# A change to a kernel

A Trainium2 kernel in raw Bass. Each change is traced through the code before it is run; then its result is given, and at the end why.

## The inputs

From the reference program:

~~~python
D_MODEL = 2048
BATCH = 1
SEQ = 256
DEPTH = 2
HEAD_DIM = 64
A_Q_HEADS = D_MODEL // (2 * HEAD_DIM)
A_KV_HEADS = 2
A_WINDOW = 128
B_HEADS = D_MODEL // (2 * HEAD_DIM)
C_HEADS = D_MODEL // HEAD_DIM
C_PAIRS = ((128, 1), (512, 4), (2048, 16))
BLOCK = 128
D_FF = ((8 * D_MODEL // 3 + 255) // 256) * 256
N_EVEN = (DEPTH + 1) // 2
N_ODD = DEPTH // 2
EVEN_IN = (A_Q_HEADS + 2 * A_KV_HEADS + 3 * B_HEADS) * HEAD_DIM
EVEN_OUT = (A_Q_HEADS + B_HEADS) * HEAD_DIM
ODD_IN = 3 * C_HEADS * HEAD_DIM
ODD_OUT = C_HEADS * HEAD_DIM
RMS_EPS = 1e-6
kernel_name = 'hybrid_swa_sink_stickbreak_dilated'
_drawn_inputs = setup_inputs
def setup_inputs(seed: int = 0) -> dict:
    key = jax.random.key(seed)
    ks = jax.random.split(key, 15)
    def normal(k, shape, scale):
        return jax.random.normal(k, shape, jnp.float32) * scale
    out_scale = (2.0 * DEPTH) ** -0.5
    return {
        'x': normal(ks[0], (BATCH, SEQ, D_MODEL), 1.0),
        'attn_norm': 1.0 + normal(ks[1], (DEPTH, D_MODEL), 0.1),
        'ffn_norm': 1.0 + normal(ks[2], (DEPTH, D_MODEL), 0.1),
        'even_w_in': normal(ks[3], (N_EVEN, D_MODEL, EVEN_IN), D_MODEL ** -0.5),
        'even_q_norm': 1.0 + normal(ks[4], (N_EVEN, HEAD_DIM), 0.1),
        'even_k_norm': 1.0 + normal(ks[5], (N_EVEN, HEAD_DIM), 0.1),
        'even_sinks': normal(ks[6], (N_EVEN, A_Q_HEADS), 0.5),
        'even_w_out': normal(ks[7], (N_EVEN, EVEN_OUT, D_MODEL), EVEN_OUT ** -0.5 * out_scale),
        'odd_w_in': normal(ks[8], (N_ODD, D_MODEL, ODD_IN), D_MODEL ** -0.5),
        'odd_q_norm': 1.0 + normal(ks[9], (N_ODD, HEAD_DIM), 0.1),
        'odd_k_norm': 1.0 + normal(ks[10], (N_ODD, HEAD_DIM), 0.1),
        'odd_w_out': normal(ks[11], (N_ODD, ODD_OUT, D_MODEL), ODD_OUT ** -0.5 * out_scale),
        'ffn_w_gate': normal(ks[12], (DEPTH, D_MODEL, D_FF), D_MODEL ** -0.5),
        'ffn_w_up': normal(ks[13], (DEPTH, D_MODEL, D_FF), D_MODEL ** -0.5),
        'ffn_w_down': normal(ks[14], (DEPTH, D_FF, D_MODEL), D_FF ** -0.5 * out_scale),
    }
def setup_inputs(seed=0):
    import zlib
    import numpy as np
    out = dict(_drawn_inputs(seed))
    spreads = {}
    factors = {'even_q_norm': 6.21,
     'even_k_norm': 5.646,
     'even_sinks': 23.683,
     'odd_q_norm': 4.162,
     'odd_k_norm': 4.096}
    for name, (base, spread) in spreads.items():
        noise = np.random.default_rng([zlib.crc32(name.encode()), seed]).standard_normal(out[name].shape)
        drawn = base * np.exp(spread * noise) if base else spread * noise
        out[name] = __import__('jax').numpy.asarray(drawn.astype(out[name].dtype))
    for name, factor in factors.items():
        out[name] = (out[name] * factor).astype(out[name].dtype)
    return out
~~~

## The kernel

This version passes the check below. Parts that the changes do not touch are left out, as marked.

~~~python
from contextlib import ExitStack, contextmanager
import numpy as np
import concourse.bass as bass
from concourse import mybir
F32 = mybir.dt.float32
F32R = mybir.dt.float32r
ALU = mybir.AluOpType
ACT = mybir.ActivationFunctionType
AX_X = mybir.AxisListType.X
P = 128
HD = 64
GROUP = 8
NB = 512
CHUNK = 4 * NB
HALF = CHUNK // 2
RAW = 4
SPLIT = 4
AHEAD = 3
EPS = 1e-6
NEG = -1e30
PLAIN_Q, PLAIN_K = -1, -2
S384 = 3 * P
PAIRS = GROUP // 2
FOUR = (0, 1, 2, 3)
GROUPS_A = ((4, 7, 10, 13, 16, 19, 22, 25, 28, 31, 34), (0, 1, 2, 3, None, 4, 5, 6, 7))
FIRST_B = ((38, 41, 44, 47, 50, 53), FOUR)
SLOTS24 = ((1, 5, 9, 13, 17, 21), FOUR)
class Count:
    def __init__(self):
        self.c, self.per, self.i = 0, 0, None
    def past(self, n):
        return self.i is not None or self.c >= n
    def value(self, more=0, unit=1):
        at = (self.c + more) * unit
        return at if self.i is None else self.i * (self.per * unit) + at
    def slot(self, ring, more=0):
        assert self.per % ring == 0
        return (self.c + more) % ring
    def turn(self, ring, more=0, plus=0, unit=1):
        at = ((self.c + more) // ring + plus) * unit
        return at if self.i is None else self.i * (self.per // ring * unit) + at
class Counts:
    def __init__(self):
        self.half = Count()
        self.chunk = Count()
        self.x = Count()
        self.xT = Count()
        self.rms = Count()
        self.norm = Count()
        self.qkT = Count()
        self.pair = Count()
        self.hT = Count()
        self.kt = Count()
        self.sets = [Count(), Count()]
    @contextmanager
    def loop(self, eng, rounds, sets=(0, 0), **per):
        known = {"half": self.half, "chunk": self.chunk, "norm": self.norm, "qkT": self.qkT, "pair": self.pair,
                 "hT": self.hT, "kt": self.kt}
        every = [(v, per.get(k, 0)) for k, v in known.items()] + list(zip(self.sets, sets))
        start = [v.c for v, _ in every]
        with eng.Fori(0, rounds) as i:
            for v, k in every:
                v.i, v.per = (i, k) if k else (None, 0)
            yield i
            for (v, k), c in zip(every, start):
                assert v.c == c + k, (v.c, c, k)
                v.i, v.c, v.per = None, c + rounds * k, 0
def steps_at(slots, k, kind):
    at, pairs = slots
    out = []
    for i, t in enumerate(at):
        qk, mid, pv = (pairs[v] if 0 <= v < len(pairs) else None for v in (i, i - 1, i - 2))
        gone = sum(v is not None for v in pairs[:max(i - 2, 0)])
        if t == k:
            last = [("qk", qk, gone), ("hi", pv, gone)]
            out += [("mid", mid, gone), ("pv", pv, gone)] + (last if kind == "stick" else last[::-1])
        if t + 1 == k:
            out += [("scale", qk, gone), ("lo", pv, gone)]
    return [step for step in out if step[1] is not None]
def make_constants(n_a, n_c):
# ... lines 81 to 88 left out
    parts = {
# ... lines 90 to 96 left out
        "slopes": np.tile(np.concatenate([2.0 ** (-8.0 * np.arange(1, n_a + 1) / n_a),
# ... lines 98 to 102 left out
def decoder_kernel(nc, widths, x_in, attn_norm, ffn_norm, even_w_in, even_q_norm, even_k_norm, even_sinks,
                   even_w_out, odd_w_in, odd_q_norm, odd_k_norm, odd_w_out, w_gate, w_up, w_down,
                   consts, c_mask_in, out):
    _, SEQ, D = x_in.shape
    FF = w_gate.shape[2]
    MT = SEQ // P
    KT = D // P
    JB = D // NB
    FB = FF // NB
    FK = FF // P
    NA = even_sinks.shape[1]
    NC = D // HD
    CG = NC // GROUP
    assert MT == 2 and KT == 16 and JB == 4 and NA == 2 * GROUP and FF % NB == 0
    AQ, AK = NA * HD, 2 * HD
# ... lines 118 to 121 left out
    BIG = ("minus_dist", "a_mask", "b_keep", "b_mask", "tri", "ones")
    CONSTS = len(widths) - 1 - len(BIG) + 8 + 1
    HALVES = 4 + 8 * 8 + 2 * 4 * 8 + 3 * CG * 8 + 2 * (2 * FB * 8 + FK * 2)
    BQ = AQ + 2 * AK
    with ExitStack() as ctx:
        def sb(name, shape, dt, stack=ctx):
            return stack.enter_context(nc.sbuf_tensor(name, shape, dt))
        def sem(name):
            return ctx.enter_context(nc.semaphore(name))
# ... lines 131 to 137 left out
        with ExitStack() as s1:
            stage_hi = sb("stage_hi", [P, 4, SEQ], F32R, s1)
            stage_lo = sb("stage_lo", [P, 4, SEQ], F32R, s1)
            hT = sb("hT", [P, FK, SEQ], F32, s1)
            silu_g = sb("silu_g", [P, MT, NB], F32, s1)
            hid = sb("hid", [P, MT, NB], F32, s1)
        oT_hi = sb("oT_hi", [P, KT, SEQ], F32R)
        oT_lo = sb("oT_lo", [P, KT, SEQ], F32R)
        q_nat = sb("q_nat", [P, MT, NB], F32)
        k_nat = sb("k_nat", [P, MT, NB], F32)
        v_nat = sb("v_nat", [P, MT, NB], F32)
        qT = sb("qT", [P, 4, SEQ], F32)
        kT = sb("kT", [P, 4, SEQ], F32)
        sq = sb("sq", [P, MT, NB], F32)
        s_buf = sb("s_buf", [P, 2, S384], F32)
        p_buf = sb("p_buf", [P, 2, S384], F32)
        t_buf = sb("t_buf", [P, 2, S384], F32)
        c = {n: sb(n, [P, w], F32) for n, w in widths.items()}
        ident = c["ident"]
        gains = sb("gains", [P, 2 * 2 * KT], F32)
        qk_gain = sb("qk_gain", [P, 4], F32)
        sinks = sb("sinks", [P, NA], F32)
        sumsq = sb("sumsq", [P, MT, JB], F32)
        msq = sb("msq", [P, MT], F32)
# ... lines 162 to 169 left out
        acc = [ctx.enter_context(nc.psum_tensor(f"acc{i}", [P, NB], F32)) for i in range(4)]
        work_all = ctx.enter_context(nc.psum_tensor("work", [P, 4, NB], F32))
        work = [work_all[:, i, :] for i in range(4)]
# ... lines 173 to 182 left out
        acc_free = [sem(f"acc_free{i}") for i in range(2)]
# ... lines 184 to 201 left out
        pt_ready = sem("pt_ready")
        log_ready = sem("log_ready")
        mid_ready = sem("mid_ready")
        o_done = sem("o_done")
        ohi_ready = sem("ohi_ready")
        oT_ready = sem("oT_ready")
        hT_done = sem("hT_done")
        hT_ready = sem("hT_ready")
        shi_ready = sem("shi_ready")
        slo_ready = sem("slo_ready")
        abs_ready = sem("abs_ready")
        exp_ready = sem("exp_ready")
        sum_made = sem("sum_made")
# ... lines 215 to 225 left out
        def xT_banks(j, pair):
            return (work[0:2], work[2:4], acc[0:2])[j % 2 if pair is None else pair]
        def heads_view(t):
            return t.rearrange("p m (h d) -> p (m h) d", d=HD)
        k_dup = k_nat[:, 0, :].rearrange("p (m n) -> p m n", m=MT)
        def score_banks(j, kind):
            b0 = 0 if kind == "soft" else 2 * (j % 2)
            return work_all[:, b0:b0 + 2, 0:S384]
        def out_banks(j, kind):
            b0 = 2 if kind == "soft" else 2 * (j % 2)
            return work_all[:, b0:b0 + 2, S384:NB]
        def both(t):
            return t.unsqueeze(1).broadcast_to([P, 2, S384])
        def taken_out(eng, n):
            for free, taken in zip(acc_free, n.sets):
                if taken.past(1):
                    eng.wait_ge(free, taken.value())
        def walk(eng, e):
# ... lines 244 to 246 left out
            def half(**what):
                e.half(**what)
                n.half.c += 1
            def evacuate(dst, acc_set):
                e.evacuate(dst, acc_set)
                n.sets[acc_set].c += 1
            def xT(gain, j, needs=None, pair=None):
                e.xT(gain, j, needs, pair)
                n.xT.c += 1
            def norm_b(t):
                e.norm_b(t)
                n.norm.c += 1
            def qkT(src, dst, gain):
                e.qkT(src, dst, gain)
                n.qkT.c += 1
            def attend(slots, k, kind, kt0, layer_c=None, kv=None):
                for what, j, gone in steps_at(slots, k, kind):
                    e.attend(what, j, gone, kind, kt0, layer_c, kv)
                if k == slots[0][-1] + 1:
                    n.pair.c += sum(v is not None for v in slots[1])
            def block(acc_set, src=(xT_hi, xT_lo), extra=None, first=False, added=None):
                x0 = n.xT.c // JB * JB if n.xT.c % JB else n.xT.c - JB
                for k in range(8):
                    half(src=src, kts=(2 * k, 2 * k + 1), acc_set=acc_set, start=k == 0, stop=k == 7,
                         needs=(xT_ready, x0 + k // 2 + 1) if first else None, added=added)
                    if extra:
                        extra(k)
            def residual(banks):
                e.residual(banks)
                n.x.c += 1
            def down_residual(j, behind=0):
                e.down_residual(j, behind)
                n.x.c += 1
            def rms(step):
                if 0 <= step < JB:
                    e.squares(step)
                if step == JB:
                    e.rms()
                    n.rms.c += 1
# ... lines 286 to 309 left out
            def feed_forward(layer):
                x0 = n.x.c
                def with_gate(k):
                    if k == 1:
                        xT(2 + layer, 3, x0)
                    rms(k - 2)
                block(0, extra=with_gate, first=True, added=x0 - 1)
                e.gate(0)
                n.sets[0].c += 1
                block(1, added=x0)
                e.up(1)
                n.sets[1].c += 1
                def hidden(j):
                    e.hidden(j)
                    n.hT.c += 1
                def ff_block(j, extra=None):
                    block(0, extra=lambda k: hidden(j) if k == 2 else None)
                    e.gate(0)
                    n.sets[0].c += 1
                    block(1, extra=extra)
                    e.up(1)
                    n.sets[1].c += 1
                def stage(kt, slot):
                    e.stage(kt, slot)
                    n.kt.c += 1
                with n.loop(eng, FB - 2, half=16, sets=(1, 1), hT=1) as j:
                    ff_block(j)
                ff_block(FB - 2, lambda k: stage(0, 0) if k == 5 else None)
                def rows(at, tiles=4, start=False):
                    for t in range(tiles):
                        half(down=0, stage=t, start=start and t == 0)
                        if start and t == 0:
                            hidden(FB - 1)
                        stage(at + t + 1, (t + 1) % 4)
                        half(down=1, stage=t, start=start and t == 0)
                rows(0, start=True)
                with n.loop(eng, FK // 4 - 2, half=8, kt=4) as j:
                    rows(j * 4 + 4)
                rows(FK - 4, tiles=2)
                x0 = n.x.c
                stage(FK - 1, 3)
                half(down=0, stage=2, staged_since=1)
# ... lines 352 to 375 left out
            def with_a_queries(k):
                rms(k + 1)
                if k == 3:
                    e.evacuate_kv(1)
                    n.sets[1].c += 1
                if k == 4:
                    norm_a(k_dup)
                if k == 6:
                    norm_b(k_dup)
# ... lines 385 to 424 left out
            def with_queries(k):
                if k == 0:
                    down_residual(3, 1)
                if k == 1:
                    xT(1, 2, x0, pair=1)
                if k == 3:
                    xT(1, 3, x0 + 1, pair=0)
                rms(k - 2)
# ... lines 433 to 442 left out
                def at(t):
                    attend(SLOTS24, t, "soft", g * 4, slope0)
                    if t in (11, 19):
                        norm_a(q_nat if t == 11 else k_nat)
                    if t in (14, 22):
                        norm_b(q_nat if t == 14 else k_nat)
                    if t == 21:
                        qkT(q_nat, qT, 2)
# ... lines 451 to 460 left out
            feed_forward(1)
        def nothing(*args, **named):
            return None
        class Steps:
            def __init__(self, begin=nothing, first_split=nothing, half=nothing, evacuate=nothing,
                         evacuate_kv=nothing, xT=nothing, norm_a=nothing, norm_b=nothing, qkT=nothing,
                         attend=nothing, partial=nothing, residual=nothing, down_residual=nothing,
                         squares=nothing, rms=nothing, gate=nothing, up=nothing, hidden=nothing, stage=nothing):
                self.n, self.begin, self.first_split = None, begin, first_split
                self.half, self.evacuate, self.evacuate_kv, self.xT = half, evacuate, evacuate_kv, xT
                self.norm_a, self.norm_b, self.qkT, self.attend = norm_a, norm_b, qkT, attend
                self.partial, self.residual, self.down_residual = partial, residual, down_residual
                self.squares, self.rms = squares, rms
                self.gate, self.up, self.hidden, self.stage = gate, up, hidden, stage
        block = ctx.enter_context(nc.Block())
        @block.sync
        def _(sp):
            n = Counts()
            def chunk(src, tiles=None):
                if n.chunk.past(RAW):
                    sp.wait_ge(lo_ready, n.chunk.value(1 - RAW, unit=2))
                s = n.chunk.slot(RAW)
                dst = raw[:, s, :]
                if tiles:
                    dst = dst.rearrange("p (t n) -> p t n", t=tiles)
                sp.dma_start(dst, src).then_inc(raw_loaded[s], 16)
                n.chunk.c += 1
            def columns(w, cols, which=range(KT // 4)):
                wv = w.rearrange("(c t p) n -> c p t n", t=4, p=P)
                for k in which:
                    chunk(wv[k][:, :, cols], 4)
            def out_projection(w):
                for which in (range(3), [3]):
                    for j in range(JB):
                        columns(w, slice(j * NB, (j + 1) * NB), which)
            def feed_forward(layer):
                with n.loop(sp, FB, chunk=8) as j:
                    columns(w_gate[layer], bass.ds(j * NB, NB))
                    columns(w_up[layer], bass.ds(j * NB, NB))
                with n.loop(sp, FK // 4 - 1, chunk=4) as j:
                    for t in range(4):
                        chunk(w_down[layer][bass.ds(j * (4 * P) + t * P, P), :])
                for t in (FK - 4, FK - 3):
                    chunk(w_down[layer][t * P:(t + 1) * P, :])
                rest = w_down[layer][(FK - 2) * P:, :].rearrange("(t p) n -> p t n", p=P)
                for b in range(2):
                    chunk(rest[:, :, b * HALF:(b + 1) * HALF], 2)
# ... lines 508 to 538 left out
        def _(pool):
            def begin():
                for name in widths:
                    if name not in BIG and name != "ident":
                        pool.dma_start(c[name][:, :],
                                       consts[:, OFF[name]:OFF[name] + widths[name]]).then_inc(const_loaded, 16)
                for col, g in enumerate((even_q_norm, even_k_norm, odd_q_norm, odd_k_norm)):
                    for r in range(2):
                        pool.dma_start(qk_gain[r * HD:(r + 1) * HD, col:col + 1],
                                       g.rearrange("a d -> d a")).then_inc(const_loaded, 16)
                pool.dma_start(sinks[:, :], even_sinks[0:1, :].broadcast_to([P, NA])).then_inc(const_loaded, 16)
                pool.wait_ge(const_loaded, 16 * CONSTS)
            def rms():
                pool.wait_ge(msq_ready, e.n.rms.value(1))
                pool.tensor_tensor(rstd[:, :], msq[:, :], c["half"][:, 0:MT], ALU.pow).then_inc(rstd_ready, 1)
            def norm_b(t):
                pool.wait_ge(hsum_ready, e.n.norm.value(1))
                w = GROUP if t is k_dup else MT * GROUP
                pool.tensor_tensor(hrstd[:, 0:w], hsum[:, 0:w], c["half"][:, 0:w], ALU.pow).then_inc(hrstd_ready, 1)
            e = Steps(begin=begin, rms=rms, norm_b=norm_b)
            walk(pool, e)
        @block.scalar
        def _(act):
            def split(more):
                n = e.n
                if n.half.i is None and n.half.c + more >= HALVES:
                    return
                s, r = n.half.slot(SPLIT, more), n.half.slot(2 * RAW, more)
                act.wait_ge(raw_loaded[r // 2], n.half.turn(2 * RAW, more, plus=1, unit=16))
                if n.half.i is not None or n.half.c + more >= SPLIT:
                    act.wait_ge(half_used, n.half.value(more + 1 - SPLIT))
                act.activation(w_hi[:, s, :], raw[:, r // 2, (r % 2) * HALF:(r % 2 + 1) * HALF],
                               ACT.Copy).then_inc(hi_ready, 1)
            def begin():
                for r, g in ((0, attn_norm), (2 * KT, ffn_norm)):
                    act.dma_start(s_buf[r:r + 2 * KT, 0, 0:P],
                                  g.rearrange("l (t p) -> (l t) p", p=P)).then_inc(gain_loaded, 16)
                act.preload_act_table_set("natural_log_exp_and_others")
                act.wait_ge(gainT_done, 1)
                act.activation(gains[:, :], work[3][:, 0:4 * KT], ACT.Copy).then_inc(gains_ready, 1)
                act.wait_ge(gains_ready, 1)
            def evacuate(dst, acc_set):
                n = e.n
                act.wait_ge(half_used, n.half.value())
                act.wait_ge(rstd_ready, n.rms.value())
                if dst is v_nat:
                    act.wait_ge(o_done, n.pair.value())
                elif n.qkT.past(1):
                    act.wait_ge(qkT_done, n.qkT.value())
                for m in range(MT):
                    last = act.activation(dst[:, m, :], acc[2 * acc_set + m][:, :], ACT.Copy, scale=rstd[:, m:m + 1])
                last.then_inc(acc_free[acc_set], 1)
            def evacuate_kv(acc_set):
                act.wait_ge(half_used, e.n.half.value())
                act.wait_ge(rstd_ready, 1)
                for m in range(MT):
                    for g in range(2):
                        for r in range(2):
                            act.activation(k_dup[:, m, (2 * g + r) * HD:(2 * g + r + 1) * HD],
                                           acc[2 * acc_set + m][:, g * HD:(g + 1) * HD], ACT.Copy,
                                           scale=rstd[:, m:m + 1])
                    last = act.activation(v_nat[:, m, 0:AK], acc[2 * acc_set + m][:, AK:2 * AK], ACT.Copy,
                                          scale=rstd[:, m:m + 1])
                last.then_inc(acc_free[acc_set], 1)
            def xT_high(gain, j, needs, pair):
                act.wait_ge(xT_done, e.n.xT.value(1))
                for t in range(4):
                    kt = 4 * j + t
                    last = act.activation(xT_hi[:, kt, :],
                                          xT_banks(j, pair)[t // 2][:, (t % 2) * SEQ:(t % 2 + 1) * SEQ],
                                          ACT.Copy, scale=gains[:, gain * KT + kt:gain * KT + kt + 1])
                last.then_inc(xhi_ready, 1)
            def squares(j):
                n = e.n
                if n.rms.c == 0:
# ... lines 614 to 616 left out
                if n.rms.c or j:
                    act.wait_ge(sumsq_ready, n.rms.c * JB + j)
                for m in range(MT):
                    waste = (t_buf, p_buf)[m][:, :, :].rearrange("p a b -> p (a b)")[:, 0:NB]
                    last = act.activation(waste, x[:, m, j * NB:(j + 1) * NB], ACT.Square,
                                          accum_out=sumsq[:, m, j:j + 1])
                last.then_inc(sumsq_ready, 1)
            def qkT(src, dst, gain):
                act.wait_ge(qkT_done, e.n.qkT.value(1))
                if e.n.qkT.c == 0 and e.n.qkT.i is None:
                    act.wait_ge(qgain_made, 1)
                banks = work[2:4] if dst is kT else work[0:2]
                if src is k_dup:
                    banks = banks[0:1]
                scale = {PLAIN_Q: HD ** -0.5, PLAIN_K: 1.0}[gain] if gain < 0 else qk_gain[:, gain:gain + 1]
                for b, bank in enumerate(banks):
                    last = act.activation(dst[:, 2 * b:2 * b + 2, :].rearrange("p a b -> p (a b)"), bank[:, :],
                                          ACT.Copy, scale=scale)
                last.then_inc(qkT_ready, 1)
            def attend(what, j, gone, kind, kt0, slope, kv):
                n = e.n
                pair = n.pair.value(j + 1)
                before = n.pair.value(j) if n.pair.past(1) or j else None
                if what == "hi":
                    act.wait_ge(o_done, pair)
                    dst = oT_hi[:, bass.ds(kt0 + j, 1), :].rearrange("p a (m q) -> p (a m) q", m=MT)
                    act.activation(dst, out_banks(j, kind), ACT.Copy).then_inc(ohi_ready, 1)
                if (what, kind) == ("mid", "soft"):
                    act.wait_ge(mid_done, pair)
                    if before is not None:
                        act.wait_ge(o_done, before)
                    act.activation(t_buf[:, :, :], work_all[:, 2:4, 0:S384], ACT.Copy).then_inc(pt_ready, 1)
                if (what, kind) == ("mid", "stick"):
                    act.wait_ge(s_ready, pair)
                    act.activation(p_buf[:, :, :], p_buf[:, :, :], ACT.Exp).then_inc(pt_ready, 1)
                if (what, kind) == ("qk", "soft"):
                    act.wait_ge(s_ready, pair)
                    if before is not None:
                        act.wait_ge(mid_done, before)
                    for b in range(2):
                        for m, (lo, hi) in enumerate(((0, P), (P, S384))):
                            last = act.activation(p_buf[:, b, lo:hi], s_buf[:, b, lo:hi], ACT.Exp,
                                                  bias=nmax[:, b, m:m + 1], accum_out=den[:, b, m:m + 1])
                        if kv is not None:
                            at = slope + 2 * j + b
                            last = act.activation(sink_e[:, b, :], nmax[:, b, :], ACT.Exp, bias=sinks[:, at:at + 1])
                    last.then_inc(p_made, 1)
                if (what, kind) == ("qk", "stick"):
                    act.wait_ge(s_done, pair)
                    act.wait_ge(mid_ready, before)
                    k = pair - NA // 2
                    act.activation(s_buf[:, :, :], score_banks(j, kind), ACT.Abs).then_inc(abs_ready, 1)
                    act.wait_ge(abs_ready, k)
                    act.activation(s_buf[:, :, :], s_buf[:, :, :], ACT.Exp, scale=-1.0).then_inc(exp_ready, 1)
                    act.wait_ge(exp_ready, k)
                    act.activation(s_buf[:, :, :], s_buf[:, :, :], ACT.Ln, bias=1.0).then_inc(log_ready, 1)
            def gate(acc_set):
                n = e.n
                act.wait_ge(half_used, n.half.value())
                act.wait_ge(rstd_ready, n.rms.value())
                if n.sets[1].past(1):
                    act.wait_ge(acc_free[1], n.sets[1].value())
                for m in range(MT):
                    last = act.activation(silu_g[:, m, :], acc[2 * acc_set + m][:, :], ACT.Silu,
                                          scale=rstd[:, m:m + 1])
                last.then_inc(acc_free[acc_set], 1)
            def hidden(j):
                act.wait_ge(hT_done, e.n.hT.value(1))
                for b in range(2):
                    last = act.activation(hT[:, bass.ds(j * 4 + 2 * b, 2), :].rearrange("p a b -> p (a b)"),
                                          work[2 + b][:, :], ACT.Copy)
                last.then_inc(hT_ready, 1)
            def stage(kt, t):
                n = e.n
                act.wait_ge(hT_ready, n.hT.value())
                if n.kt.past(4):
                    act.wait_ge(half_used, n.half.value(-4))
                act.activation(stage_hi[:, t, :], hT[:, bass.ds(kt, 1), :].rearrange("p a b -> p (a b)"),
                               ACT.Copy).then_inc(shi_ready, 1)
            e = Steps(begin=begin, first_split=split, half=lambda **w: split(AHEAD), evacuate=evacuate,
                      evacuate_kv=evacuate_kv, xT=xT_high, squares=squares, qkT=qkT, attend=attend,
                      gate=gate, hidden=hidden, stage=stage)
            walk(act, e)
        @block.vector
        def _(dve):
            def split(more):
                n = e.n
                if n.half.i is None and n.half.c + more >= HALVES:
                    return
                s, r = n.half.slot(SPLIT, more), n.half.slot(2 * RAW, more)
                dve.wait_ge(hi_ready, n.half.value(more + 1))
                dve.tensor_tensor(w_lo[:, s, :], raw[:, r // 2, (r % 2) * HALF:(r % 2 + 1) * HALF],
                                  w_hi[:, s, :].bitcast(F32), ALU.subtract).then_inc(lo_ready, 1)
            def first_split(k):
                if k < AHEAD - 1:
                    split(k)
            def evacuate_kv(acc_set):
                dve.wait_ge(const_loaded, 16 * CONSTS)
                for col in (0, 2):
                    last = dve.tensor_scalar(qk_gain[:, col:col + 1], qk_gain[:, col:col + 1], HD ** -0.5, None,
                                             ALU.mult)
                last.then_inc(qgain_made, 1)
            def xT_low(gain, j, needs, pair):
                dve.wait_ge(xhi_ready, e.n.xT.value(1))
                for t in range(4):
                    kt = 4 * j + t
                    last = dve.scalar_tensor_tensor(
                        out=xT_lo[:, kt, :], in0=xT_banks(j, pair)[t // 2][:, (t % 2) * SEQ:(t % 2 + 1) * SEQ],
                        scalar=gains[:, gain * KT + kt:gain * KT + kt + 1], in1=xT_hi[:, kt, :].bitcast(F32),
                        op0=ALU.mult, op1=ALU.subtract)
                last.then_inc(xT_ready, 1)
            def rms():
                k = e.n.rms.value(1)
                dve.wait_ge(sumsq_ready, k * JB)
                dve.tensor_reduce(msq[:, :], sumsq[:, :, :], AX_X, ALU.add).then_inc(sum_made, 1)
                dve.wait_ge(sum_made, k)
                dve.tensor_scalar(msq[:, :], msq[:, :], 1.0 / D, EPS, ALU.mult, ALU.add).then_inc(msq_ready, 1)
            def norm_a(t):
                k = e.n.norm.value(1)
                v = heads_view(t)
                w = v.shape[1]
                sqv = sq[:, :, :].rearrange("p m n -> p (m n)")[:, 0:w * HD].rearrange("p (h d) -> p h d", d=HD)
                taken_out(dve, e.n)
                dve.tensor_tensor(sqv, v, v, ALU.mult).then_inc(sq_made, 1)
                dve.wait_ge(sq_made, k)
                dve.tensor_reduce(hsum[:, 0:w], sqv, AX_X, ALU.add).then_inc(hsum_made, 1)
                dve.wait_ge(hsum_made, k)
                dve.tensor_scalar(hsum[:, 0:w], hsum[:, 0:w], 1.0 / HD, EPS, ALU.mult, ALU.add).then_inc(hsum_ready, 1)
            def norm_b(t):
                v = heads_view(t)
                w = v.shape[1]
                dve.wait_ge(hrstd_ready, e.n.norm.value(1))
                dve.tensor_tensor(v, v, hrstd[:, 0:w].unsqueeze(2).broadcast_to([P, w, HD]),
                                  ALU.mult).then_inc(normed, 1)
            def attend(what, j, gone, kind, kt0, slope, kv):
                n = e.n
                pair = n.pair.value(j + 1)
# ... lines 754 to 772 left out
                        last = dve.scalar_tensor_tensor(out=s_buf[:, b, :], in0=c["minus_dist"][:, :],
                                                        scalar=c["slopes"][:, at], in1=work[b][:, 0:S384],
                                                        op0=ALU.mult, op1=ALU.add)
# ... lines 776 to 817 left out
            def partial(banks, j):
                n = e.n
                dve.wait_ge(half_used, n.half.value())
                dve.wait_ge(sumsq_ready, n.rms.value(unit=JB))
                for m in range(MT):
                    xs = x[:, m, j * NB:(j + 1) * NB]
                    last = dve.tensor_tensor(xs, banks[m][:, :], xs, ALU.add)
                last.then_inc(acc_free[j % 2], 1)
            def residual(banks):
                n = e.n
                j = n.x.c % JB
                dve.wait_ge(half_used, n.half.value())
                for s in range(2):
                    dve.wait_ge(acc_free[s], n.sets[s].value())
                for m in range(MT):
                    xs = x[:, m, j * NB:(j + 1) * NB]
                    last = dve.tensor_tensor(xs, banks[m][:, :], xs, ALU.add)
                last.then_inc(x_ready, 1)
            def down_residual(j, behind):
                n = e.n
                final = n.x.c >= 3 * JB
                halves = n.x.c // (2 * JB) * 2 + j // 2
                dve.wait_ge(sumsq_ready, n.rms.value(unit=JB))
                for m in range(MT):
                    at = MT * (j % 2) + m
# ... lines 843 to 851 left out
                    last.then_inc(x_ready, 1)
            def up(acc_set):
                n = e.n
                dve.wait_ge(half_used, n.half.value())
                dve.wait_ge(acc_free[0], n.sets[0].value())
                if n.hT.past(1):
                    dve.wait_ge(hT_done, n.hT.value())
                for m in range(MT):
                    last = dve.scalar_tensor_tensor(out=hid[:, m, :], in0=acc[2 * acc_set + m][:, :],
                                                    scalar=rstd[:, m:m + 1], in1=silu_g[:, m, :],
                                                    op0=ALU.mult, op1=ALU.mult)
                last.then_inc(acc_free[acc_set], 1)
            def stage(kt, t):
                dve.wait_ge(shi_ready, e.n.kt.value(1))
                dve.tensor_tensor(stage_lo[:, t, :], hT[:, bass.ds(kt, 1), :].rearrange("p a b -> p (a b)"),
                                  stage_hi[:, t, :].bitcast(F32), ALU.subtract).then_inc(slo_ready, 1)
            e = Steps(first_split=first_split, half=lambda **w: split(AHEAD - 1), evacuate_kv=evacuate_kv, xT=xT_low,
                      rms=rms, norm_a=norm_a, norm_b=norm_b, attend=attend, partial=partial,
                      residual=residual, down_residual=down_residual, up=up, stage=stage)
            walk(dve, e)
        @block.tensor
        def _(pe):
            def begin():
                pe.wait_ge(gain_loaded, 16 * 3)
                pe.transpose(work[3][:, 0:4 * KT], s_buf[0:4 * KT, 0, 0:P],
                             ident[0:4 * KT, 0:4 * KT]).then_inc(gainT_done, 1)
            def three(out_ps, x_hi, x_lo, wh, wl, start, stop):
                pe.matmul(out_ps, x_hi, wh, start=start, stop=False)
                pe.matmul(out_ps, x_hi, wl, start=False, stop=False)
                return pe.matmul(out_ps, x_lo, wh, start=False, stop=stop)
            def half(src=None, kts=None, acc_set=None, start=False, stop=False, width=NB, needs=None,
                     added=None, down=None, stage=None, staged_since=0):
                n = e.n
                s = n.half.slot(SPLIT)
                pe.wait_ge(lo_ready, n.half.value(1))
                if down is None:
                    if start and n.sets[acc_set].past(1):
                        pe.wait_ge(acc_free[acc_set], n.sets[acc_set].value())
                    if start and added is not None:
                        pe.wait_ge(x_ready, added)
                    if needs is not None:
                        pe.wait_ge(*needs)
                    for a, kt in enumerate(kts):
                        wh, wl = (w[:, s, a * width:(a + 1) * width] for w in (w_hi, w_lo))
                        for m in range(MT):
                            rows = slice(m * P, (m + 1) * P)
                            last = three(acc[2 * acc_set + m][:, 0:width], src[0][:, kt, rows], src[1][:, kt, rows],
                                         wh, wl, start and a == 0, stop and a == len(kts) - 1)
                else:
                    if down == 0:
                        pe.wait_ge(slo_ready, n.kt.value(-staged_since))
                    if start:
                        pe.wait_ge(acc_free[down], n.sets[down].value())
                    for b in (1, 0) if start else (0, 1):
                        if start and (down, b) == (1, 0):
                            pe.wait_ge(hT_ready, n.hT.value())
                        wh, wl = (w[:, s, b * NB:(b + 1) * NB] for w in (w_hi, w_lo))
                        for m in range(MT):
                            rows = slice(m * P, (m + 1) * P)
                            last = three(down_bank[2 * down + b][m][:, :], stage_hi[:, stage, rows],
                                         stage_lo[:, stage, rows], wh, wl, start, stop)
                            if stop and (b, m) != (1, MT - 1):
                                last.then_inc(sums_done, 1)
                last.then_inc(half_used, 1)
            def four_by_two(src, banks, tiles=4):
                for t in range(tiles):
                    for m in range(MT):
                        at = (t % 2) * SEQ + m * P
                        last = pe.transpose(banks[t // 2][:, at:at + P], src(m, t), ident[:, :])
                return last
            def xT(gain, j, needs, pair):
                n = e.n
                if needs is None:
                    pe.wait_ge(x_loaded[j], 32)
                else:
                    pe.wait_ge(x_ready, needs)
                if n.xT.c >= 2:
                    pe.wait_ge(xT_ready, n.xT.c - 1)
                if n.xT.c == 1:
                    pe.wait_ge(gains_ready, 1)
                four_by_two(lambda m, t: x[:, m, (4 * j + t) * P:(4 * j + t + 1) * P],
                            xT_banks(j, pair)).then_inc(xT_done, 1)
            def qkT(src, dst, gain):
                n = e.n
                if gain < 0:
                    taken_out(pe, n)
                else:
                    pe.wait_ge(normed, n.norm.value())
                if dst is kT and n.pair.past(1):
                    pe.wait_ge(oT_ready, n.pair.value())
                banks = work[2:4] if dst is kT else work[0:2]
                four_by_two(lambda m, t: src[:, m, t * P:(t + 1) * P], banks,
                            2 if src is k_dup else 4).then_inc(qkT_done, 1)
            def hidden(j):
                n = e.n
                pe.wait_ge(acc_free[1], n.sets[1].value())
                if n.hT.past(1):
                    pe.wait_ge(hT_ready, n.hT.value())
                four_by_two(lambda m, t: hid[:, m, t * P:(t + 1) * P], work[2:4]).then_inc(hT_done, 1)
            def attend(what, j, gone, kind, kt0, slope, kv):
                n = e.n
                pair = n.pair.value(j + 1)
                rows = [slice(b * HD, (b + 1) * HD) for b in range(2)]
                if what == "pv":
                    pe.wait_ge(pt_ready, pair)
                    if n.pair.past(1) or j:
                        pe.wait_ge(oT_ready, n.pair.value(j))
                    pt, o = t_buf if kind == "soft" else p_buf, out_banks(j, kind)
                    for k, m, first, stop in ((0, 1, True, False), (0, 0, True, True), (1, 1, False, True)):
                        for b in range(2):
                            h = 2 * (j % 4) + b if kv is None else j // 4
                            last = pe.matmul(o[rows[b], m, :], v_nat[:, k, h * HD:(h + 1) * HD],
                                             pt[:, b, (k + m) * P:(k + m + 1) * P], start=first, stop=stop)
                    last.then_inc(o_done, 1)
                if (what, kind) == ("mid", "soft"):
                    pe.wait_ge(mid_ready, pair)
                    if n.pair.past(1) or j:
                        pe.wait_ge(pt_ready, n.pair.value(j))
                    if n.pair.past(1) or gone:
                        pe.wait_ge(oT_ready, n.pair.value(gone))
                    for b in range(2):
                        for k in range(3):
                            last = pe.transpose(work[2 + b][:, k * P:(k + 1) * P], p_buf[:, b, k * P:(k + 1) * P],
                                                ident[:, :])
                    last.then_inc(mid_done, 1)
                if (what, kind) == ("mid", "stick"):
                    pe.wait_ge(mid_ready, pair)
                    pe.wait_ge(oT_ready, n.pair.value(gone))
                    banks = score_banks(j, kind)
                    for b in range(2):
                        pe.matmul(banks[:, b, :], c["tri"][:, :], t_buf[:, b, :], start=False, stop=False,
                                  skip_group_check=True)
                        last = pe.matmul(banks[:, b, P:SEQ], c["ones"][:, :], t_buf[:, b, SEQ:S384], start=False,
                                         stop=True, skip_group_check=True)
                    last.then_inc(mid_done, 1)
                if what == "qk" and j % PAIRS == 0:
                    pe.wait_ge(qkT_ready, n.qkT.value())
                    taken_out(pe, n)
                if (what, kind) == ("qk", "soft"):
                    key = j if kv is None else j // 4
                    for m, (lo, hi) in ((1, (P, S384)), (0, (0, P))):
                        for b in range(2):
                            last = pe.matmul(work[b][:, lo:hi], qT[rows[b], j % 4, m * P:(m + 1) * P],
                                             kT[rows[b], key, 0:hi - lo], start=True, stop=True)
                    last.then_inc(s_done, 1)
                if (what, kind) == ("qk", "stick"):
                    banks = score_banks(j, kind)
                    for b in range(2):
                        pe.matmul(banks[:, b, 0:SEQ], kT[rows[b], j, 0:P], qT[rows[b], j, :], start=True, stop=False,
                                  skip_group_check=True)
                    for b in range(2):
                        last = pe.matmul(banks[:, b, SEQ:S384], kT[rows[b], j, P:SEQ], qT[rows[b], j, P:SEQ],
                                         start=False, stop=False, skip_group_check=True)
                    last.then_inc(s_done, 1)
            e = Steps(begin=begin, half=half, xT=xT, qkT=qkT, hidden=hidden, attend=attend)
            walk(pe, e)
_INS = ['x', 'attn_norm', 'ffn_norm', 'even_w_in', 'even_q_norm', 'even_k_norm', 'even_sinks', 'even_w_out',
        'odd_w_in', 'odd_q_norm', 'odd_k_norm', 'odd_w_out', 'ffn_w_gate', 'ffn_w_up', 'ffn_w_down']
def kernel(**inputs):
    import numpy as _np
    import concourse.bacc as _bacc
# ... lines 1013 to 1017 left out
    for name, a in [(name, inputs[name]) for name in _INS] + [('consts', consts), ('c_mask', c_mask)]:
        a = _np.ascontiguousarray(a)
        arrays[f"in_{name}_dram"] = a
        args.append(nc.dram_tensor(f"in_{name}_dram", a.shape, _mybir.dt.from_np(a.dtype), kind="ExternalInput").ap())
    args.append(nc.dram_tensor("out_0_dram", inputs['x'].shape, _mybir.dt.float32, kind="ExternalOutput").ap())
# ... lines 1023 to 1026 left out
~~~

## The check

Each version is built for the chip and then run in the instruction-level simulator with its race detector on. The run must end, and the outputs must be finite and agree with the reference within bounds. A version can fail by a data race, a semaphore race, a deadlock, NaN or inf, wrong values, a read of memory that it has not written, or a refusal by the build. The simulator fills memory that was never written with NaN and refuses most reads of bytes that still belong to an earlier tile.

## Change 1, to the kernel above

~~~diff
--- before.py
+++ after.py
@@ -4,6 +4,7 @@
 from concourse import mybir
 F32 = mybir.dt.float32
 F32R = mybir.dt.float32r
+U16 = mybir.dt.uint16
 ALU = mybir.AluOpType
 ACT = mybir.ActivationFunctionType
 AX_X = mybir.AxisListType.X
@@ -141,6 +142,8 @@
             hT = sb("hT", [P, FK, SEQ], F32, s1)
             silu_g = sb("silu_g", [P, MT, NB], F32, s1)
             hid = sb("hid", [P, MT, NB], F32, s1)
+            words = sb("words", [P, 2, MT, NB], U16, s1)
+            wordsT = sb("wordsT", [P, 2, 4, SEQ], U16, s1)
         oT_hi = sb("oT_hi", [P, KT, SEQ], F32R)
         oT_lo = sb("oT_lo", [P, KT, SEQ], F32R)
         q_nat = sb("q_nat", [P, MT, NB], F32)
@@ -152,6 +155,7 @@
         s_buf = sb("s_buf", [P, 2, S384], F32)
         p_buf = sb("p_buf", [P, 2, S384], F32)
         t_buf = sb("t_buf", [P, 2, S384], F32)
+        sb("pad", [P, 1024], F32)
         c = {n: sb(n, [P, w], F32) for n, w in widths.items()}
         ident = c["ident"]
         gains = sb("gains", [P, 2 * 2 * KT], F32)
@@ -205,7 +209,8 @@
         o_done = sem("o_done")
         ohi_ready = sem("ohi_ready")
         oT_ready = sem("oT_ready")
-        hT_done = sem("hT_done")
+        words_ready = sem("words_ready")
+        wordsT_loaded = sem("wordsT_loaded")
         hT_ready = sem("hT_ready")
         shi_ready = sem("shi_ready")
         slo_ready = sem("slo_ready")
@@ -319,11 +324,16 @@
                 block(1, added=x0)
                 e.up(1)
                 n.sets[1].c += 1
-                def hidden(j):
-                    e.hidden(j)
-                    n.hT.c += 1
+                def hidden(j, k):
+                    if k == 1:
+                        e.hidden_words()
+                    if k == 3:
+                        e.hidden_turn()
+                    if k == 7:
+                        e.hidden(j)
+                        n.hT.c += 1
                 def ff_block(j, extra=None):
-                    block(0, extra=lambda k: hidden(j) if k == 2 else None)
+                    block(0, extra=lambda k: hidden(j, k))
                     e.gate(0)
                     n.sets[0].c += 1
                     block(1, extra=extra)
@@ -338,10 +348,12 @@
                 def rows(at, tiles=4, start=False):
                     for t in range(tiles):
                         half(down=0, stage=t, start=start and t == 0)
-                        if start and t == 0:
-                            hidden(FB - 1)
+                        if start:
+                            hidden(FB - 1, 2 * t)
                         stage(at + t + 1, (t + 1) % 4)
                         half(down=1, stage=t, start=start and t == 0)
+                        if start:
+                            hidden(FB - 1, 2 * t + 1)
                 rows(0, start=True)
                 with n.loop(eng, FK // 4 - 2, half=8, kt=4) as j:
                     rows(j * 4 + 4)
@@ -465,13 +477,15 @@
             def __init__(self, begin=nothing, first_split=nothing, half=nothing, evacuate=nothing,
                          evacuate_kv=nothing, xT=nothing, norm_a=nothing, norm_b=nothing, qkT=nothing,
                          attend=nothing, partial=nothing, residual=nothing, down_residual=nothing,
-                         squares=nothing, rms=nothing, gate=nothing, up=nothing, hidden=nothing, stage=nothing):
+                         squares=nothing, rms=nothing, gate=nothing, up=nothing, hidden_words=nothing,
+                         hidden_turn=nothing, hidden=nothing, stage=nothing):
                 self.n, self.begin, self.first_split = None, begin, first_split
                 self.half, self.evacuate, self.evacuate_kv, self.xT = half, evacuate, evacuate_kv, xT
                 self.norm_a, self.norm_b, self.qkT, self.attend = norm_a, norm_b, qkT, attend
                 self.partial, self.residual, self.down_residual = partial, residual, down_residual
                 self.squares, self.rms = squares, rms
                 self.gate, self.up, self.hidden, self.stage = gate, up, hidden, stage
+                self.hidden_words, self.hidden_turn = hidden_words, hidden_turn
         block = ctx.enter_context(nc.Block())
         @block.sync
         def _(sp):
@@ -680,12 +694,16 @@
                     last = act.activation(silu_g[:, m, :], acc[2 * acc_set + m][:, :], ACT.Silu,
                                           scale=rstd[:, m:m + 1])
                 last.then_inc(acc_free[acc_set], 1)
-            def hidden(j):
-                act.wait_ge(hT_done, e.n.hT.value(1))
-                for b in range(2):
-                    last = act.activation(hT[:, bass.ds(j * 4 + 2 * b, 2), :].rearrange("p a b -> p (a b)"),
-                                          work[2 + b][:, :], ACT.Copy)
-                last.then_inc(hT_ready, 1)
+            def hidden_turn():
+                n = e.n
+                act.wait_ge(words_ready, n.hT.value(1))
+                if n.hT.past(1):
+                    act.wait_ge(hT_ready, n.hT.value())
+                act.nop(nofuse=True)
+                for w in range(2):
+                    for m in range(MT):
+                        act.dma_start_transpose(wordsT[:, w, :, m * P:(m + 1) * P],
+                                                words[:, w, m, :]).then_inc(wordsT_loaded, 16)
             def stage(kt, t):
                 n = e.n
                 act.wait_ge(hT_ready, n.hT.value())
@@ -695,7 +713,7 @@
                                ACT.Copy).then_inc(shi_ready, 1)
             e = Steps(begin=begin, first_split=split, half=lambda **w: split(AHEAD), evacuate=evacuate,
                       evacuate_kv=evacuate_kv, xT=xT_high, squares=squares, qkT=qkT, attend=attend,
-                      gate=gate, hidden=hidden, stage=stage)
+                      gate=gate, hidden_turn=hidden_turn, stage=stage)
             walk(act, e)
         @block.vector
         def _(dve):
@@ -855,19 +873,37 @@
                 dve.wait_ge(half_used, n.half.value())
                 dve.wait_ge(acc_free[0], n.sets[0].value())
                 if n.hT.past(1):
-                    dve.wait_ge(hT_done, n.hT.value())
+                    dve.wait_ge(words_ready, n.hT.value())
                 for m in range(MT):
                     last = dve.scalar_tensor_tensor(out=hid[:, m, :], in0=acc[2 * acc_set + m][:, :],
                                                     scalar=rstd[:, m:m + 1], in1=silu_g[:, m, :],
                                                     op0=ALU.mult, op1=ALU.mult)
                 last.then_inc(acc_free[acc_set], 1)
+            def hidden_words():
+                n = e.n
+                dve.wait_ge(acc_free[1], n.sets[1].value())
+                if n.hT.past(1):
+                    dve.wait_ge(wordsT_loaded, n.hT.value(unit=4 * 16))
+                pairs = hid[:, :, :].rearrange("p m n -> p (m n)").bitcast(U16).rearrange("p (n w) -> p n w", w=2)
+                for w in range(2):
+                    last = dve.tensor_copy(words[:, w, :, :].rearrange("p m n -> p (m n)"), pairs[:, :, w])
+                last.then_inc(words_ready, 1)
+            def hidden(j):
+                n = e.n
+                dve.wait_ge(wordsT_loaded, n.hT.value(1, unit=4 * 16))
+                pairs = hT[:, bass.ds(j * 4, 4), :].rearrange("p a q -> p (a q)").bitcast(U16)
+                for w in range(2):
+                    last = dve.tensor_copy(pairs.rearrange("p (n w) -> p n w", w=2)[:, :, w],
+                                           wordsT[:, w, :, :].rearrange("p a q -> p (a q)"))
+                last.then_inc(hT_ready, 1)
             def stage(kt, t):
                 dve.wait_ge(shi_ready, e.n.kt.value(1))
                 dve.tensor_tensor(stage_lo[:, t, :], hT[:, bass.ds(kt, 1), :].rearrange("p a b -> p (a b)"),
                                   stage_hi[:, t, :].bitcast(F32), ALU.subtract).then_inc(slo_ready, 1)
             e = Steps(first_split=first_split, half=lambda **w: split(AHEAD - 1), evacuate_kv=evacuate_kv, xT=xT_low,
                       rms=rms, norm_a=norm_a, norm_b=norm_b, attend=attend, partial=partial,
-                      residual=residual, down_residual=down_residual, up=up, stage=stage)
+                      residual=residual, down_residual=down_residual, up=up, hidden_words=hidden_words,
+                      hidden=hidden, stage=stage)
             walk(dve, e)
         @block.tensor
         def _(pe):
@@ -902,9 +938,7 @@
                         pe.wait_ge(slo_ready, n.kt.value(-staged_since))
                     if start:
                         pe.wait_ge(acc_free[down], n.sets[down].value())
-                    for b in (1, 0) if start else (0, 1):
-                        if start and (down, b) == (1, 0):
-                            pe.wait_ge(hT_ready, n.hT.value())
+                    for b in range(2):
                         wh, wl = (w[:, s, b * NB:(b + 1) * NB] for w in (w_hi, w_lo))
                         for m in range(MT):
                             rows = slice(m * P, (m + 1) * P)
@@ -942,12 +976,6 @@
                 banks = work[2:4] if dst is kT else work[0:2]
                 four_by_two(lambda m, t: src[:, m, t * P:(t + 1) * P], banks,
                             2 if src is k_dup else 4).then_inc(qkT_done, 1)
-            def hidden(j):
-                n = e.n
-                pe.wait_ge(acc_free[1], n.sets[1].value())
-                if n.hT.past(1):
-                    pe.wait_ge(hT_ready, n.hT.value())
-                four_by_two(lambda m, t: hid[:, m, t * P:(t + 1) * P], work[2:4]).then_inc(hT_done, 1)
             def attend(what, j, gone, kind, kt0, slope, kv):
                 n = e.n
                 pair = n.pair.value(j + 1)
@@ -1003,7 +1031,7 @@
                         last = pe.matmul(banks[:, b, SEQ:S384], kT[rows[b], j, P:SEQ], qT[rows[b], j, P:SEQ],
                                          start=False, stop=False, skip_group_check=True)
                     last.then_inc(s_done, 1)
-            e = Steps(begin=begin, half=half, xT=xT, qkT=qkT, hidden=hidden, attend=attend)
+            e = Steps(begin=begin, half=half, xT=xT, qkT=qkT, attend=attend)
             walk(pe, e)
 _INS = ['x', 'attn_norm', 'ffn_norm', 'even_w_in', 'even_q_norm', 'even_k_norm', 'even_sinks', 'even_w_out',
         'odd_w_in', 'odd_q_norm', 'odd_k_norm', 'odd_w_out', 'ffn_w_gate', 'ffn_w_up', 'ffn_w_down']
~~~

### Trace

1. The diff, hunk by hunk.
 - `U16` is a new alias.
 - `words` [P,2,2,512] and `wordsT` [P,2,4,256], both u16, join stack `s1`. `pad` [P,1024] F32 joins the outer stack after `t_buf`.
 - `hT_done` goes; `words_ready` and `wordsT_loaded` come.
 - `hidden(j, k)` spreads over k = 1, 3, 7 in `ff_block`. In `rows(0, start=True)` it is called with 2t and 2t+1.
 - `Steps` gets two defaults.
 - ACT: the copy from `work[2:4]` to `hT` goes; four transposing DMAs come.
 - DVE: `up` waits on `words_ready`. `hidden_words` splits `hid` into half-words; `hidden` reassembles `hT`.
 - PE: `hidden` goes, with its waits on `acc_free[1]` and `hT_ready`. The b order at `start`, and the wait there, go too.

2. Space and aliasing. `with ExitStack() as s1` closes before `oT_hi` is made, so the two families share addresses.
 - Old family, in bytes per partition: `stage_hi` and `stage_lo` 0..8192, `hT` (FF = 5632, FK = 44) 8192..53248, `silu_g` ..57344, `hid` ..61440, `words` ..65536, `wordsT` ..69632.
 - Other family: `oT_hi`, `oT_lo` ..32768, the three `*_nat` ..45056, `qT`, `kT` ..53248, `sq` ..57344, `s_buf` ..60416, `p_buf` ..63488, `t_buf` ..66560, `pad` ..70656.
 - Does `wordsT` reach the constants `c`? 69632 < 70656, so `pad` covers it. Growth is 4096 bytes; the total cannot be formed from the printed lines.

3. Who else touches 61440..69632? `words` lies over `p_buf` and `t_buf`; `wordsT` lies over the last 1024 bytes of `t_buf`, then `pad`.
 - `squares` writes `waste`, the first 2048 bytes of `t_buf` (63488..65536) and of `p_buf` (60416..62464), both partly inside `words`.
 - In `feed_forward` the squares run at k = 2..5 of the first block, and DVE's `rms` at k = 6 waits `sumsq_ready >= k * JB` for all four. DVE writes `words` only in `ff_block`, later in its own order.
 - PE's attend reads of `t_buf` and `p_buf` precede out-projection matmuls, whose `half_used` DVE awaits in `up`. DVE's first `words` write follows that, and ACT's DMA into `wordsT` follows `words_ready`.
 - Afterwards, ACT can overwrite these regions only after `stage` has awaited `hT_ready` including the last block. DVE raises that after reading `wordsT`, which itself follows `wordsT_loaded`. Both directions are ordered.

4. The chain for the first trip, j = 0 of layer 0. `up` of block 0 writes `hid` and increments `acc_free[1]`.
 - At k = 1 DVE waits `acc_free[1] >= n.sets[1].value()`. The Trainium skill states that the vector engine's drain does not make a same-engine read safe; this semaphore wait does.
 - Inside the loop `past(1)` is true, so it waits `wordsT_loaded >= 0`, met at once. Two copies run, and `words_ready` goes to 1.
 - At k = 3 ACT waits `words_ready >= 1` and `hT_ready >= 0`, then issues four DMAs that add 64.
 - At k = 7 DVE waits `wordsT_loaded >= 64`, writes `hT` tiles 0..3 and raises `hT_ready` to 1.
 - `up` of block 1 then sees hT = 1 and waits `words_ready >= 1`, so `hid` is free.

5. A middle trip, j = 4. `hidden_words` waits `wordsT_loaded >= 256`, the reads of the previous `words`. ACT waits `words_ready >= 5` and `hT_ready >= 4`, so `wordsT` has been consumed. DVE waits 320.
 Can the shared DMA semaphore mislead? Only full multiples of 64 are awaited, and the next four are issued only after `hT_ready`, which follows the previous full count. A partial set cannot meet a wait.

6. The last trip, `hidden(FB - 1, k)` with FB = 11. `hidden(9)` ran in `ff_block(9)`, so hT is 10 during `rows(0)`.
 - The calls give k = 0, 1, ..., 7 over t = 0..3. k = 1 follows the down=1 half of t = 0, k = 3 that of t = 1, k = 7 that of t = 3; only then does hT become 11.
 - The stages in `rows(0)` are tiles 1..4, belonging to blocks 0 and 1, and wait `hT_ready >= 10`, which is enough. Tile 5 onward waits 11; tiles 40..43 are written by then.
 - In layer 1 the same walk runs from base 11, ending at `wordsT_loaded` 1408.

7. Can the waits close a cycle? DVE at k = 7 waits for DMAs that ACT issues at k = 3. ACT's wait there is on DVE's k = 1 work, which waits only on DVE's own `up`. ACT's splits up to k = 3 need `half_used` from earlier halves, whose `lo_ready` DVE supplied before k = 7. PE waits on neither new semaphore. No cycle appears.

8. The removed PE waits. `work[2:4]` is no longer written by `hidden`.
 - The `down_bank` definition is left out. The old `(down, b) == (1, 0)` wait on `hT_ready` fits a bank that `hidden` used.
 - The latest visible use in the phase is `xT(2 + layer, 3, x0)`, with `pair=None`, j = 3: `work[2:4]`. Its readers are ACT and DVE, and `needs=(xT_ready, x0 + k // 2 + 1)` at k = 6 makes PE wait for the fourth `xT_ready` before the loop.
 - The accumulator banks keep `pe.wait_ge(acc_free[down], ...)`. The order of b is free, since the banks differ.

9. Does `hT` have proper ordering with its new writer? ACT's `stage` waits `hT_ready`, now a cross-engine wait. DVE's `stage` waits `shi_ready`, raised after ACT's wait, so DVE's own write is complete. On rewriting in layer 1, DVE has already awaited every `shi_ready`. PE's reads of `oT_hi` and `oT_lo` under `hT` are covered by `half_used` in `up`.

10. Values. `hid` per partition is 1024 floats; `pairs[:, :, w]` takes half-word w. Integers below 65536 pass the fp32 datapath exactly, as the Trainium skill states for integers below 2^24.
 - Transposing `words[:, w, m, :]` [128, 512] into `wordsT[:, w, :, m*128:(m+1)*128]` [128, 4, 128] should place row q, column a·128+p at (p, a, q). `hT[p, 4j+a, m·128+q]` is rebuilt from the same w.
 - That equals the old `four_by_two` layout: column t·P of tile t, at m·P.

11. Operand rules. The Trainium skill asks for a hardware-generated queue, an SBUF destination, 2-byte elements, partitions in sixteens and 32-byte alignment. ACT issues it, u16 is 2 bytes, 128 partitions, steps of 256 and 512 bytes. The skill names bf16 and fp16 and does not say how a u16 or three-dimensional destination is judged by the builder.
 - Only ACT transposes, so no second transposing stream exists in the printed lines.
 - The bitcast of a register-offset slice of `hT` doubles element offsets; nothing printed contradicts it.

12. Weighing. No fault was followed to a failure. The riskiest new access is the transposing DMA into `wordsT` over `t_buf`, ordered by `act.wait_ge(words_ready, n.hT.value(1))` and read after `dve.wait_ge(wordsT_loaded, n.hT.value(1, unit=4 * 16))`. What remains is the builder's view of the transpose's shape and dtype, and the space total. The forecast is a pass.

Verdict before the run: it passes the check (chance of passing: 77 in 100).

### Result

The version passed the check.

## Why change 1 passed

A near version read memory that it had not written, or went out of bounds:

~~~text
RuntimeError: Attempt to read data for sbuf tensor minus_dist (id: 31) accessed memory that's potentially conflicting with
  - wordsT (line 129, 
~~~

From that version to this one:

~~~diff
--- before.py
+++ after.py
@@ -156,4 +156,5 @@
         p_buf = sb("p_buf", [P, 2, S384], F32)
         t_buf = sb("t_buf", [P, 2, S384], F32)
+        sb("pad", [P, 1024], F32)
         c = {n: sb(n, [P, w], F32) for n, w in widths.items()}
         ident = c["ident"]
~~~

The riskiest place is the reuse of SBUF. `stage_hi` through `wordsT` live in `s1`, which closes before `oT_hi` is made, so the later tensors take the same bytes. Counted from the family's base, `hid` ends at 61440, `words` at 65536 and `wordsT` at 69632 bytes per partition. The other family ends at 66560 with `t_buf`; `sb("pad", [P, 1024], F32)` adds 4096 and ends at 70656, so the constants in `c` start above `wordsT`.

The near version lacks only that line. Its constants start at 66560, and 3072 bytes of `wordsT` fall on them. The message names `minus_dist` and `wordsT`, which fits: the transposing DMAs would overwrite a constant that attention reads. Harm on a chip is likely, but not run.

The rule, from the code and the message: bytes released by a closed stack are reused, and a tensor that lives through the kernel must not lie under one that is written later. `words` and `wordsT` do lie over `p_buf` and `t_buf`, which is sound because those are dead during `ff_block` and `rows`, ordered by `half_used`, `words_ready`, `wordsT_loaded` and `hT_ready`. The simulator's pass does not settle the chip's view of a u16 transpose.

The trace in hindsight. Step 2 decided it: 69632 < 70656, so `pad` covers `wordsT`; the near run confirms the overlap without it. False details: step 3 says "DVE writes `words` only in `ff_block`", but `rows(0, start=True)` also calls `hidden(FB - 1, 1)`. It also calls both waste areas "partly inside `words`"; that of `t_buf`, 63488..65536, is wholly inside. Step 7 says the k = 1 work "waits only on DVE's own `up`", but `hidden_words` also waits on `wordsT_loaded`; the earlier trip's DMAs meet it, so no cycle follows. Step 8 rested on the left-out `down_bank`. The pass settles, for build and simulator, the transpose's dtype and shape and the space total.

To carry over. When tensors are added to a stack that closes early, sum both families that share its bytes and check that the longer one does not reach tensors that stay live, such as constants.
